# A change to a kernel

A Trainium2 kernel in raw Bass. Each change is traced through the code before it is run; then its result is given, and at the end why.

## The inputs

From the reference program:

~~~python
D_MODEL = 2048
BATCH = 1
SEQ = 256
DEPTH = 2
GRID_W = 64
CTX_LEN = 256
D_MIX = D_MODEL
SGU_WIDTH = D_MIX // 2
SGU_GROUPS = 8
SGU_GROUP_DIM = SGU_WIDTH // SGU_GROUPS
CHUNK = 128
ATTN_WIDTH = D_MIX - SGU_WIDTH
HEAD_DIM = 128
N_Q_HEADS = ATTN_WIDTH // HEAD_DIM
N_KV_HEADS = 2
KV_WIDTH = N_KV_HEADS * HEAD_DIM
Q_BLOCK = 128
ROPE_THETA = 10000.0
EPS = 1e-6
SPLIT_POINTS = (
    SGU_WIDTH,
    2 * SGU_WIDTH,
    3 * SGU_WIDTH,
    3 * SGU_WIDTH + ATTN_WIDTH,
    3 * SGU_WIDTH + ATTN_WIDTH + KV_WIDTH,
    3 * SGU_WIDTH + ATTN_WIDTH + 2 * KV_WIDTH,
)
KV_START = SPLIT_POINTS[3]
KV_END = SPLIT_POINTS[5]
D_IN = SPLIT_POINTS[5] + ATTN_WIDTH
DEPTH_2 = 4
N_MIXERS = 4
N_SSD = (DEPTH_2 + 3) // 4
N_FOX = (DEPTH_2 + 2) // 4
N_MLA = (DEPTH_2 + 1) // 4
N_S5 = DEPTH_2 // 4
ALPHA = (2.0 * DEPTH_2) ** 0.25
BETA = (8.0 * DEPTH_2) ** -0.25
LN_EPS = 1e-5
RMS_EPS = 1e-6
SSD_EXPAND = 2
SSD_D_INNER = SSD_EXPAND * D_MODEL
SSD_HEADDIM = 64
SSD_GROUPS = 8
def setup_inputs(seed=0):
    out = dict(first_inputs(seed))
    for name, value in second_inputs(seed + 1).items():
        if name != "x":
            out[name + "_2"] = value
    return out
def setup_inputs(seed=0):
    import zlib
    import numpy as np
    out = dict(_drawn_inputs(seed))
    spreads = {}
    factors = {'ctx': 5.32,
     'norm_w': 8.0,
     'b_mod': 6.511,
     'b_sgu': 8.0,
     'v_norm_w': 8.0,
     'q_norm_w': 8.0,
     'k_norm_w': 8.0,
     'ssd_conv_b_2': 200.0,
     'ssd_d_2': 200.0,
     'ssd_norm_w_2': 64.0,
     'mla_q_norm_2': 8.0,
     'mla_kv_norm_2': 8.0,
     's5_lambda_re_2': 64.0,
     's5_lambda_im_2': 64.0,
     's5_log_step_2': 64.0,
     's5_b_re_2': 64.0,
     's5_b_im_2': 64.0,
     's5_c_re_2': 64.0,
     's5_c_im_2': 64.0,
     's5_d_2': 8.0,
     's5_w_glu_2': 3.788,
     's5_b_glu_2': 64.0,
     'ssd_a_log_2': 2.813}
    for name, (base, spread) in spreads.items():
        noise = np.random.default_rng([zlib.crc32(name.encode()), seed]).standard_normal(out[name].shape)
        drawn = base * np.exp(spread * noise) if base else spread * noise
        out[name] = jnp.asarray(drawn.astype(out[name].dtype))
    for name, factor in factors.items():
        out[name] = (out[name] * factor).astype(out[name].dtype)
    return out
~~~

## The kernel

This version passes the check below. Parts that the changes do not touch are left out, as marked.

~~~python
import math
from contextlib import ExitStack
from dataclasses import dataclass, field
from typing import Any, Callable
import numpy as np
import concourse.bass as bass
from concourse import mybir
F32 = mybir.dt.float32
F32R = mybir.dt.float32r
I32 = mybir.dt.int32
ACT = mybir.ActivationFunctionType
ALU = mybir.AluOpType
# ... lines 13 to 15 left out
KT = D // P
T = 256
# ... lines 18 to 21 left out
CHUNK = 128
N_Q, N_KV = 8, 2
EPS_RMS, EPS_LN = 1e-6, 1e-5
# ... lines 25 to 38 left out
LATE_RING = 4
# ... lines 40 to 55 left out
    at, out = 0, {}
# ... lines 57 to 63 left out
    def __init__(self, sem, count=0):
        self.sem, self.count = sem, count
# ... lines 66 to 71 left out
        self.sem, self.base = sem, base
    def at(self, n):
        return self.base + n
class Order:
    def __init__(self, eng, sem):
        self.eng, self.sem, self.n = eng, sem, 0
    def step(self):
        self.n = self.n + 1
        return self.n
# ... lines 81 to 96 left out
    at, out = 0, {}
# ... lines 98 to 110 left out
LAYER_ORDER = [(name, i) for name in "kv" for i in range(N_KV)] \
# ... lines 112 to 173 left out
def sequence():
    first, out = first_units(), []
# ... lines 176 to 223 left out
class Block:
# ... lines 225 to 229 left out
    wait: Any = None
# ... lines 231 to 252 left out
def build(nc, ins, out):
    with ExitStack() as ctx:
# ... lines 255 to 268 left out
        norm_root = keep("norm_root", [P, T])
# ... lines 270 to 272 left out
        xT = keep("xT", [P, KT, T])
        act_hi_at = cursor[0]
        act_parts = keep("act_parts", [P, 2, 32 * T], F32R)
        act_hi, act_lo = act_parts[:, 0, :], act_parts[:, 1, :]
# ... lines 277 to 282 left out
        psum_all = ctx.enter_context(nc.psum_tensor("psum_all", [P, 8 * 512], F32))
        psum = [psum_all[:, i * 512:(i + 1) * 512] for i in range(8)]
        def param(name, a=0, b=None):
            lo, hi = PARAM_AT[name]
            return params[:, lo + a:(hi if b is None else lo + b)]
        def const(name, a=0, b=None):
            lo, hi = CONST_AT[name]
            return consts[:, lo + a:(hi if b is None else lo + b)]
# ... lines 291 to 313 left out
        def signal(name, n):
            if name not in signals:
                signals[name] = Signal(sem(name))
            return signals[name].take(n)
# ... lines 318 to 354 left out
        def split_hi(act, until):
            while split_at["act"] < min(until, N_SPLIT):
                n = split_at["act"]
                act.wait_ge(landed[n % RING], LANDED[n])
                act.activation(w_hi[:, n % RING, :], raw[:, n % RING, :], ACT.Copy).then_inc(hi_ready, 1)
                split_at["act"] = n + 1
        def split_lo(dve, until):
            while split_at["dve"] < min(until, N_SPLIT):
                n = split_at["dve"]
                dve.wait_ge(hi_ready, n + 1)
                dve.tensor_tensor(w_lo[:, n % RING, :], raw[:, n % RING, :], w_hi[:, n % RING, :].bitcast(F32),
                                  ALU.subtract).then_inc(lo_ready, 1)
                split_at["dve"] = n + 1
        def flow(blocks, banks=4, late=0, tensor_side=None, scalar_early=None, vector_side=None,
# ... lines 369 to 399 left out
            def tile_at(block, kk):
                first, at = [piece for piece in block.pieces if piece[0] <= kk][-1]
                return divmod(at + kk - first, UNIT_TILES)
            def multiply(pe, block, tiles, g):
# ... lines 404 to 410 left out
                sums = block.shape(block.bank) if block.shape else block.bank
                for kk in tiles:
# ... lines 413 to 415 left out
                    if block.wait:
                        block.wait(pe, kk)
# ... lines 418 to 450 left out
            def add_halves(dve, block, end):
# ... lines 452 to 454 left out
                dve.reduce_sum(norm_root[:, :], block.both.rearrange("p v t -> p t v"), AX_X).then_inc(halves_added, 1)
            def taken_by(g, taker):
                return isinstance(blocks[g], Block) and blocks[g].taker == taker
            def scalar(act):
# ... lines 459 to 462 left out
                for g in range(opened, slots):
# ... lines 464 to 470 left out
                    if taken_by(g, "act"):
# ... lines 472 to 475 left out
                        blocks[g].take(act, norm_root[:, :] if blocks[g].wide else blocks[g].bank).then_inc(taken["act"], 1)
# ... lines 477 to 528 left out
        def load_tokens(sp):
            sp.dma_start(xT[:, :, :], ins["x"]).then_inc(tokens_landed, 16)
# ... lines 531 to 540 left out
        def prepare_scalar(act):
            wait_inputs(act)
            act.wait_ge(zeros_written, 1)
            cond = param("cond").rearrange("p (k v) -> p k v", v=2)
# ... lines 545 to 562 left out
        def mod_copy(act, rows, panel):
# ... lines 564 to 566 left out
            act.activation(rows[panel % len(rows)][:, :], psum[6 + panel % 2], ACT.Copy).then_inc(mod_rows_ready, 1)
# ... lines 568 to 576 left out
        def early_modulate(dve, q):
            dve.wait_ge(mod_turned, q + 1)
            cols = slice(4 * q, 4 * q + 4)
            out, bias = (x.rearrange("p (h c v) -> p h c v", h=2, v=2)[:, :, cols, :].rearrange("p h b v -> p b h v")
                         for x in (modulation[:, 0:4 * KT], param("b_mod", 0, 4 * KT)))
            sums = psum[5][:, 0:16].rearrange("p (b h v) -> p b h v", h=2, v=2)
            dve.tensor_tensor(out, sums, bias, ALU.add).then_inc(mod_added, 1)
            dve.wait_ge(mod_added, q + 1)
            m = modulation[:, 2 * KT:4 * KT].rearrange("p (b v) -> p b v", v=2)[:, cols, :]
            for v in range(2):
                last = dve.scalar_tensor_tensor(out=m[:, :, v], in0=m[:, :, v], scalar=1.0,
                                                in1=param("norm_w", 4 * q, 4 * q + 4), op0=ALU.add, op1=ALU.mult)
            last.then_inc(modulated.sem, 1)
            dve.wait_ge(modulated.sem, modulated.at(q + 1))
        def mod_scale(dve, layer, panels_added):
            dve.wait_ge(mod_added, panels_added)
            m = modulation[:, layer * 96:(layer + 1) * 96].rearrange("p (b v) -> p b v", v=2)
            for v in range(2):
                dve.scalar_tensor_tensor(out=m[:, KT:2 * KT, v], in0=m[:, KT:2 * KT, v], scalar=1.0,
                                         in1=param("norm_w", layer * KT, (layer + 1) * KT),
# ... lines 597 to 606 left out
        def late_loads(pool):
# ... lines 608 to 617 left out
            pool.dma_start(xT[:, :, :], ins["x"]).then_inc(ctx_landed, 16)
# ... lines 619 to 648 left out
        def late_mod_add(dve, layer, in_layer, p):
# ... lines 650 to 652 left out
            out, bias = (x.rearrange("p (k v) -> p v k", v=2)[:, 0:n, :]
                         for x in (modulation[:, a:a + 16], param("b_mod", a, a + 16)))
            sums = psum[6 + p % 2][:, 0:8 * n].rearrange("p (v k) -> p v k", v=n)
            dve.tensor_tensor(out, sums, bias, ALU.add).then_inc(mod_added, 1)
        late_scales = signal("late_scales", 1)
        def late_add(dve, i):
# ... lines 659 to 662 left out
            for m in (2 * i, 2 * i + 1):
                k, done = m % KT, late_sums_before(m)
                dve.wait_ge(late_landed[m % LATE_RING], 16 * (m // LATE_RING + 1))
                for v in range(n):
                    sums, unit = late_sums[p % 2][v], late_units[:, m % LATE_RING, :]
                    if k == 0:
                        dve.tensor_scalar(sums, unit, s_late[:, k, v:v + 1], None, ALU.mult).then_inc(late_summed, 1)
                    else:
                        dve.wait_ge(late_summed, done - n + v + 1)
                        dve.scalar_tensor_tensor(out=sums, in0=unit, scalar=s_late[:, k, v:v + 1], in1=sums,
# ... lines 673 to 688 left out
        root0 = [norm_root, at_work("norm_root1", [P, T], 70)]
        early_squared, early_stats = signal("tiles_squared", 8), signal("tiles_summed", 2)
        early_rooted, early_scaled = signal("tiles_rooted", 2), signal("tiles_scaled", 2)
# ... lines 692 to 694 left out
        class Hand:
            first_slot, counts, opened = 0, (), 0
            def attach(self, first_slot, blocks):
                self.first_slot, self.counts = first_slot, [block.count for block in blocks]
# ... lines 699 to 708 left out
            def begin_scalar(self, act, split):
                pass
            def begin_vector(self, dve, split):
                pass
        class Affine(Hand):
            def affine(self, pairs):
                self.pairs = pairs
                n = {engine: sum(part[2] == engine for pair in pairs for part in pair[1]) for engine in ("act", "dve")}
                self.whole = {"act": signal("tiles_whole", n["act"]), "dve": signal("tiles_whole_too", n["dve"])}
                self.high, self.low = signal("tiles_high", len(pairs)), signal("tiles_low", len(pairs))
            def wait_whole(self, eng, i):
                for engine, done in self.whole.items():
                    n = sum(part[2] == engine for pair in self.pairs[:i + 1] for part in pair[1])
                    if n:
                        eng.wait_ge(done.sem, done.at(n))
            def whole_scalar(self, act, i):
                src, parts = self.pairs[i][:2]
                for j, (scale, shift, engine) in enumerate(parts):
                    if engine == "act":
                        act.activation(src[:, j, :], src[:, j, :], ACT.Identity, scale=scale, bias=shift) \
                           .then_inc(self.whole["act"].sem, 1)
            def whole_vector(self, dve, i):
                src, parts = self.pairs[i][:2]
                for j, (scale, shift, engine) in enumerate(parts):
                    if engine == "dve":
                        dve.tensor_scalar(src[:, j, :], src[:, j, :], scale, shift, ALU.mult, ALU.add) \
                           .then_inc(self.whole["dve"].sem, 1)
            def make_high(self, act, i):
                self.wait_whole(act, i)
                act.activation(self.pairs[i][2], self.pairs[i][0], ACT.Copy).then_inc(self.high.sem, 1)
            def make_low(self, dve, i):
                src, _, hi, lo = self.pairs[i]
                self.wait_whole(dve, i)
                dve.wait_ge(self.high.sem, self.high.at(i + 1))
                dve.tensor_tensor(lo, src, hi.bitcast(F32), ALU.subtract).then_inc(self.low.sem, 1)
            def make_parts(self, act, ready, split, out=True):
                n = len(self.pairs)
                for i in range(n):
                    ready(act, i)
                    self.whole_scalar(act, i)
                    if out and i != 1:
                        self.make_high(act, max(i - 1, 0))
                    split(i)
                if out:
                    self.make_high(act, n - 1)
        def pair_of(a, first, k):
            return a[:, (first + k) * T:(first + k + 2) * T].rearrange("p (k t) -> p k t", t=T)
        def tile_of(a, first, k, width, offset):
            at = (first + k) * width + offset
            return a[:, at:at + T]
        class LayerNorm(Affine):
# ... lines 760 to 782 stand in the diff
                if k < 2:
                    pe.wait_ge(self.squares_added.sem, self.squares_added.at(3))
                pe.wait_ge(self.squared.sem, self.squared.at(max(k + 1, 12)))
                return pe.matmul(self.var, const("over_d"), self.d[:, k, :], start=(k == 0), stop=(k == KT - 1))
            def tensor(self, pe, r):
                if r == 9:
# ... lines 789 to 795 stand in the diff
                if b in range(1, 8) or b in range(9, KT - 1):
                    acc = self.acc[b // 8][:, :]
                    pool.wait_ge(taken["dve"], self.counts[b])
                    n = b - 1 - b // 8
                    if b % 8 > 1:
                        pool.wait_ge(self.added.sem, self.added.at(n))
                    pool.tensor_tensor(acc, acc if b % 8 > 1 else xT[:, b - 1, :], xT[:, b, :], ALU.add) \
                        .then_inc(self.added.sem, 1)
                d = self.d
                steps = {12: [(d[:, 0:4, :], d[:, 4:8, :], 8)],
                         13: [(d[:, 0:4, :], d[:, 8:12, :], 12), (d[:, 0:2, :], d[:, 2:4, :], 12)]}
                for n, (to, of, squares) in enumerate(steps.get(r, ()), r - 12):
                    pool.wait_ge(self.squared.sem, self.squared.at(squares))
                    if n:
                        pool.wait_ge(self.squares_added.sem, self.squares_added.at(n))
                    pool.tensor_tensor(to, to, of, ALU.add).then_inc(self.squares_added.sem, 1)
            def square(self, act, a, end):
                act.wait_ge(self.centred.sem, self.centred.at(end))
                act.activation(self.d[:, a:end, :], self.d[:, a:end, :], ACT.Square).then_inc(self.squared.sem, end - a)
            def scalar(self, act, r):
                if r == 10:
                    act.wait_ge(self.half_summed.sem, self.half_summed.at(1))
# ... lines 818 to 823 stand in the diff
                dve.wait_ge(self.half_ready.sem, self.half_ready.at(1))
                dve.wait_ge(taken["dve"], self.counts[end - 1])
                dve.tensor_tensor(self.d[:, a:end, :], xT[:, a:end, :],
                                  self.half[:, :].unsqueeze(1).broadcast_to([P, end - a, T]), ALU.subtract) \
                   .then_inc(self.centred.sem, end - a)
            def vector(self, dve, r):
                if r in self.at:
                    self.centre(dve, *self.at[r])
            def begin_tensor(self, pe):
# ... lines 833 to 846 stand in the diff
                   .then_inc(self.shifted.sem, 1)
            def scale(self, dve, p):
                x = xT[:, 2 * p:2 * p + 2, :]
# ... lines 850 to 886 stand in the diff
                                                      for v in range(2)], pair_of(act_hi, 0, 2 * k), pair_of(act_lo, 0, 2 * k))
                             for k in range(KT)])
            opened = 3 * QUARTERED
            def sum_squares(self, pe, v):
                for k in range(KT):
                    if k % 4 == 0:
                        pe.wait_ge(early_squared.sem, early_squared.at(4 * v + k // 4 + 1))
                    last = pe.matmul(psum[4 + v][:, 0:T], const("over_d"), sq0[v][:, k, :], start=(k == 0),
                                     stop=(k == KT - 1))
                last.then_inc(early_stats.sem, 1)
            def open_tensor(self, pe, piece):
                for m, (q, k) in enumerate(EARLY_UNITS):
                    mod_multiply(pe, m)
                    if m in (2, 8):
                        self.sum_squares(pe, m // 8)
                    if q and k == 1:
                        mod_turn(pe, early_rows, q - 1)
                    if q and k in range(4, 4 + 2 * QUARTERED, 2):
                        piece(QUARTERED * (q - 1) + (k - 4) // 2)
                mod_turn(pe, early_rows, 3)
            def open_scalar(self, act, split_to):
                for v, src in enumerate((xT, ctxT)):
                    act.wait_ge((tokens_landed, context_landed)[v], 16)
                    for c in range(4):
                        act.activation(sq0[v][:, 4 * c:4 * c + 4, :], src[:, 4 * c:4 * c + 4, :], ACT.Square) \
                           .then_inc(early_squared.sem, 1)
                for v in range(2):
                    act.wait_ge(early_stats.sem, early_stats.at(v + 1))
                    act.activation(root0[v][:, :], psum[4 + v][:, 0:T], ACT.Sqrt, bias=const("eps_rms")) \
                       .then_inc(early_rooted.sem, 1)
                for q in range(4):
                    mod_copy(act, early_rows, q)
                    split_to(2 * q + 1)
                    act.wait_ge(early_scaled.sem, early_scaled.at(2))
                    act.wait_ge(modulated.sem, modulated.at(q + 1))
                    for k in range(4 * q, 4 * q + 4):
                        self.whole_scalar(act, k)
                        if k > 4 * q:
                            self.make_high(act, k - 1)
                    self.make_high(act, 4 * q + 3)
                    split_to(2 * q + 2)
            def open_vector(self, dve, split_to):
                ordered = order["vector"]
                for v, src in enumerate((xT, ctxT)):
                    dve.wait_ge(early_rooted.sem, early_rooted.at(v + 1))
# ... lines 932 to 938 left out
                for q in range(4):
                    early_modulate(dve, q)
                    for k in range(4 * q, 4 * q + 4):
# ... lines 942 to 944 left out
                        else:
                            self.make_low(dve, k - 1)
                    self.make_low(dve, 4 * q + 3)
                    split_to(2 * q + 2)
            def wait_tile(self, pe, k):
                pe.wait_ge(self.low.sem, self.low.at(k + 1))
        class SecondInput(Affine):
            def __init__(self, sum_bank, root_bank):
                self.sums = psum[sum_bank][:, 0:8].rearrange("p (c j) -> p c j", j=2)
                self.rows = psum[root_bank].rearrange("p (v t) -> p v t", v=2)
                self.sq = [at_work(f"layer_sq_{s}", [P, 2, T], 70 + 2 * s) for s in range(2)]
                self.cols, self.acc = at_work("layer_cols", [P, 12], 74), at_work("layer_acc", [P, 2, T], 76)
                self.tmp = at_work("layer_tmp", [P, KT, T], 16)
                self.squared, self.summed = signal("tiles_squared", KT), signal("tiles_summed", 1)
                self.added = signal("ln_added", KT - 2)
                self.spread, self.inverted = signal("ln_spread", 1), signal("ln_root_ready", 1)
                self.rooted, self.turned = signal("tiles_rooted", 1), signal("ln_root_spread", 1)
                self.scaled = signal("tiles_scaled", KT)
                self.affine([((ctxT if v else self.tmp)[:, k:k + 2, :],
                              [(mod_col(1, KT + i, v), mod_col(1, i, v),
                                "dve" if i % 2 and (v or k == 0) else "act")
                               for i in (k, k + 1)], pair_of(act_hi, v * KT, k), pair_of(act_lo, v * KT, k))
                             for k in range(0, KT, 2) for v in range(2)])
            def square(self, act, b):
# ... lines 969 to 971 left out
                for v, x in enumerate((xT, ctxT)):
                    one = act.activation(self.sq[b % 2][:, v, :], x[:, b, :], ACT.Square)
                one.then_inc(self.squared.sem, 1)
            def gpsimd(self, pool, r):
                b = r - 1
                if b in range(1, KT - 1):
# ... lines 978 to 980 left out
                    pool.tensor_tensor(self.acc[:, :, :], self.acc[:, :, :] if b > 1 else self.sq[0][:, :, :],
# ... lines 982 to 985 left out
            def column_sums(self, pe, x, j):
                for c in range(4):
                    one = pe.matmul(self.sums[:, c, j:j + 1], x[:, c // 2, c % 2 * P:c % 2 * P + P],
                                    const("over_d", 0, 1), start=True, stop=True)
                return one
            def begin_tensor(self, pe):
                pe.wait_ge(self.added.sem, self.added.at(KT - 2))
                self.column_sums(pe, self.acc, 0)
# ... lines 994 to 1001 left out
            def begin_scalar(self, act, split):
                self.square(act, KT - 1)
                act.wait_ge(self.spread.sem, self.spread.at(1))
                act.activation(self.cols[:, 4:8], self.cols[:, 0:4], ACT.Sqrt, bias=const("eps_rms")) \
                   .then_inc(self.rooted.sem, 1)
                n = len(self.pairs)
                for i in range(n):
                    act.wait_ge(self.scaled.sem, self.scaled.at(i + 1))
                    self.whole_scalar(act, i)
                    if i != 2:
                        self.make_high(act, i if i < 2 else i - 1)
                    split(i // 2)
                self.make_high(act, n - 1)
            def scale(self, dve, i):
                k, v = i // 2 * 2, i % 2
                y = (ctxT if v else self.tmp)[:, k:k + 2, :]
                dve.tensor_tensor(y, (xT, ctxT)[v][:, k:k + 2, :],
                                  self.rows[:, v, :].unsqueeze(1).broadcast_to([P, 2, T]), ALU.mult) \
                   .then_inc(self.scaled.sem, 1)
            def begin_vector(self, dve, split):
                dve.wait_ge(self.summed.sem, self.summed.at(1))
                dve.reduce_sum(self.cols[:, 0:4], self.sums, AX_X).then_inc(self.spread.sem, 1)
# ... lines 1024 to 1026 left out
                n = len(self.pairs)
                for i in range(n + 2):
                    if i < n:
                        self.scale(dve, i)
                    if 0 < i <= n:
                        dve.wait_ge(self.scaled.sem, self.scaled.at(i))
                        self.whole_vector(dve, i - 1)
                    if i >= 2:
                        self.make_low(dve, i - 2)
                        split((i - 2) // 2)
            def wait_tile(self, pe, k):
                pe.wait_ge(self.low.sem, self.low.at(k // 2 * 2 + 2))
        class Tokens(Hand):
            def __init__(self):
                self.high, self.low = signal("tiles_high", KT), signal("tiles_low", KT)
            def split_high(self, act, b):
                act.wait_ge(taken["dve"], self.counts[b])
                act.activation(tile_of(act_hi, 0, b, T, 0), xT[:, b, :], ACT.Copy).then_inc(self.high.sem, 1)
            def split_low(self, dve, b):
                dve.wait_ge(self.high.sem, self.high.at(b + 1))
                dve.tensor_tensor(tile_of(act_lo, 0, b, T, 0), xT[:, b, :], tile_of(act_hi, 0, b, T, 0).bitcast(F32),
                                  ALU.subtract).then_inc(self.low.sem, 1)
            def wait_tile(self, pe, k):
                pe.wait_ge(self.low.sem, self.low.at(k + 1))
# ... lines 1051 to 1056 left out
            def begin_scalar(self, act, split):
                self.split_high(act, KT - 1)
            def begin_vector(self, dve, split):
                self.split_low(dve, KT - 1)
        class LayerSlots:
            def __init__(self, lead, lag, turn):
                at = self.at = {block: g + lead for g, block in enumerate(LAYER_ORDER)}
                n = self.n_in = len(LAYER_ORDER) + lead
                def by_slot(first, behind):
                    return {at[first, i] + behind: i for i in range(16) if (first, i) in at}
# ... lines 1067 to 1080 left out
        def layer_flow(layer, before, behind):
# ... lines 1082 to 1103 left out
            if last:
                y_hi, y_lo = (a[:, KT * T:2 * KT * T].rearrange("p (k t) -> p k t", t=T) for a in (act_hi, act_lo))
                p_bank, s_bank = (6, 7), 4
            else:
                y_hi, y_lo = (a[:, :].rearrange("p (k t) -> p k t", t=TT) for a in (act_hi, act_lo))
                p_bank, s_bank = (2, 3), 2
            H, G = N_Q, SGU_GROUPS
# ... lines 1111 to 1244 left out
            def exponential(act, h):
# ... lines 1246 to 1252 left out
                for tile in range(2 if not last else 0):
                    one = act.activation(probs[1][:, tile, :], psum[4][:, tile * T:tile * T + T], ACT.Exp,
                                         bias=s[:, 10 + tile:11 + tile], scale=s[:, 2 + tile:3 + tile],
# ... lines 1256 to 1262 left out
            def scalar_early(act, g):
# ... lines 1264 to 1267 left out
                if g in at_slot.k_root:
# ... lines 1269 to 1272 left out
                    act.activation(root[:, :], psum[4], ACT.Sqrt, bias=const("eps_rms")).then_inc(k_rooted.sem, 1)
                if g in at_slot.v_copy:
                    j = at_slot.v_copy[g]
                    act.wait_ge(v_turned.sem, v_turned.at(j + 1))
                    act.activation(v_t[:, j, :], psum[2], ACT.Copy).then_inc(v_copied.sem, 1)
                if g in at_slot.q_rope:
# ... lines 1279 to 1282 left out
                    act.activation(stat[h % 2][:, 16:16 + chunks], psum[5][:, T:T + chunks], ACT.Sqrt,
                                   bias=const("eps_rms"), scale=1.0 / P).then_inc(q_rooted.sem, 1)
# ... lines 1285 to 1319 left out
            def head_split_high(act, h):
                act.wait_ge(gated.sem, gated.at(h + 1))
                act.activation(y_hi[:, 8 + h, :], zb[:, h, :], ACT.Copy).then_inc(head_high.sem, 1)
            def s_split_high(act, i):
                act.wait_ge(s_gated.sem, s_gated.at(i + 1))
                act.activation(y_hi[:, i, :], u[:, i, :], ACT.Copy).then_inc(s_high.sem, 1)
# ... lines 1326 to 1379 left out
            def s_finish(dve, i):
# ... lines 1381 to 1385 left out
                bias = b_sgu[:, i, :].unsqueeze(1).broadcast_to([P, chunks, CHUNK])
# ... lines 1387 to 1511 left out
            blocks = [Block(KT, TT if name in "kv" else width, both, takes[name](i),
                            wait=None if (name, i) != LAYER_ORDER[0] else before.wait_tile,
# ... lines 1514 to 1564 left out
        def s5_coefficients_scalar(act, part):
            if part == 0:
                act.activation(s5_step[:, :], param("log_step"), ACT.Exp).then_inc(s5_stepped.sem, 1)
# ... lines 1568 to 1572 left out
        def s5_coefficients_vector(dve, part):
            ordered = order["vector"]
            phase, growth, co_re, co_in, lam_r, lam_i = (x[:, :] for x in s5_table)
            step, re, im, t0, t1, t2, t3, half, sine, e1, big = (
# ... lines 1577 to 1644 left out
        def s5_lam_copy(act):
            act.wait_ge(s5_lam_turned.sem, s5_lam_turned.at(1))
            act.activation(s5_lam_stage, psum[3][0:S5_STATE_TILES, 0:2 * P], ACT.Copy).then_inc(s5_lam_copied.sem, 1)
        def s5_make_matrices(pool):
# ... lines 1649 to 1669 left out
            for k in range(KT):
# ... lines 1671 to 1692 left out
                pool.tensor_tensor(co_s, co_s, m3[:, :], ALU.subtract).then_inc(ordered.sem, 1)
# ... lines 1694 to 1700 left out
                pool.tensor_tensor(v_im, v_im, m1[:, :], ALU.subtract).then_inc(s5_made.sem, 1)
# ... lines 1702 to 1704 left out
        def ssd():
            H, G, HG = SSD_HEADS, SSD_GROUPS, SSD_HEADS // SSD_GROUPS
# ... lines 1707 to 1727 left out
            soft, ready, turned = signal("dt_soft", 1), signal("decays_ready", 1), signal("decays_turned", 1)
            tapped, convolved = signal("conv_tapped", 3 * len(convs)), signal("conv_done", len(convs))
            names = ("seg_landed", "cb", "cb_masked", "x_turned", "shifted", "decayed", "weighted", "inputs", "y", "skipped")
            seg_landed, cb_ready, cb_masked, x_turned, shifted, decayed, weighted, inputs, y_ready, skipped = (
                signal("ssd_" + n, {"seg_landed": 16 * G, "shifted": 3 * G, "decayed": 2 * G, "weighted": 2 * G}.get(n, G)) for n in names)
            gated, squared, summed = (signal("ssd_" + n, 4 * G) for n in ("gated", "squared", "summed"))
            rooted, scaled, high, low = (signal("tiles_" + n, G) for n in ("rooted", "scaled", "high", "low"))
# ... lines 1735 to 1763 left out
            def tensor_side(pe, slot):
                if slot == 4:
                    pe.wait_ge(ready.sem, ready.at(1))
# ... lines 1767 to 1803 left out
            def soften_dt(act):
                ordered = order["scalar"]
                act.wait_ge(taken["act"], blocks[0].count)
                act.activation(x[r, :], dt_raw[r, :], ACT.Identity, bias=param("dt_bias")[r, :]).then_inc(ordered.sem, 1)
# ... lines 1808 to 1813 left out
            def take_columns(act):
# ... lines 1815 to 1817 left out
                act.activation(dt_cols[:, :, :], ps[:, 3:5, :], ACT.Copy).then_inc(order["scalar"].sem, 1)
# ... lines 1819 to 1828 left out
            def shift(act, g, part):
                if part == 0:
                    act.wait_ge(seg_landed.sem, seg_landed.at(16 * g + 16))
                for j in ((0, 1, 2), (3, 4, 5), (6, 7))[part]:
                    for k in range(3):
                        s = seg[:, j, k * P:(k + 1) * P]
                        one = act.activation(s, s, ACT.Relu, bias=src_cum[:, g * HG + j, k:k + 1], scale=-1.0)
                one.then_inc(shifted.sem, 1)
            def decay(act, g, half):
                act.wait_ge(shifted.sem, shifted.at(3 * g + 2 + half))
                s = seg[:, 4 * half:4 * half + 4, :]
                act.activation(s, s, ACT.Exp, scale=-1.0).then_inc(decayed.sem, 1)
            def scalar_early(act, slot):
# ... lines 1842 to 1853 left out
                for g in root_at.get(slot, ()):
                    act.wait_ge(summed.sem, summed.at(4 * g + 4))
                    if g:
                        act.wait_ge(scaled.sem, scaled.at(g))
                    act.activation(root[:, :], psum[7][:, 0:T], ACT.Sqrt, bias=const("eps_rms")).then_inc(rooted.sem, 1)
                for g in split_at.get(slot, ()):
                    act.wait_ge(scaled.sem, scaled.at(g + 1))
# ... lines 1861 to 1867 left out
            def decays(dve, step):
# ... lines 1869 to 1875 left out
                else:
# ... lines 1877 to 1888 left out
                    dve.tensor_scalar(red[r, 1, :], acs[r, 0, :], acs[r, 0, P - 1:P], None, ALU.subtract) \
                       .then_inc(ready.sem, 1)
# ... lines 1891 to 1903 left out
            def weigh(dve, g, half):
                dve.wait_ge(decayed.sem, decayed.at(2 * g + 1 + half))
# ... lines 1906 to 1909 left out
            def vector_side(dve, slot):
# ... lines 1911 to 1947 left out
                for g in scale_at.get(slot, ()):
# ... lines 1949 to 1957 left out
                    one.then_inc(scaled.sem, 1)
                for g in split_at.get(slot, ()):
                    dve.wait_ge(high.sem, high.at(g + 1))
                    cols = slice(g % 4 * 4, g % 4 * 4 + 4)
                    dve.tensor_tensor(y_lo[g // 4][:, cols, :], z_place(g)[:, :, :], y_hi[g // 4][:, cols, :].bitcast(F32),
                                      ALU.subtract).then_inc(low.sem, 1)
            def gpsimd_side(pool):
                pool.wait_ge(ready.sem, ready.at(1))
# ... lines 1966 to 1972 left out
            def take_conv(block):
                def take(act, ps):
# ... lines 1975 to 1978 left out
                    act.activation(conv_acc[i % 2][:, :], ps, ACT.Identity, scale=conv_col(block, 3),
                                   bias=param("conv_b", b, b + 1))
                    return act.activation(conv_x[i % 2][:, :], ps, ACT.Copy)
                return take
            def take_z(k):
                def take(act, ps):
                    if k // 4 in (2, 3):
                        act.wait_ge(low.sem, low.at(k // 4 - 1))
# ... lines 1987 to 1993 left out
            def wait_result(pe, kk):
                if kk % 4 == 0:
                    pe.wait_ge(low.sem, low.at(kk // 4 + 1))
            blocks = []
            for kind, n in SSD_ORDER:
                take = take_dt if kind == "dt" else take_z(n) if kind == "z" else take_conv((kind, n))
                blocks.append(Block(KT, T, act_rhs(T), take, wait=None if blocks else tokens_in.wait_tile,
# ... lines 2001 to 2023 left out
        class CausalHeads:
# ... lines 2025 to 2075 left out
            def copy(self, act, h):
# ... lines 2077 to 2079 left out
                act.activation(self.probs_t[h % 2][:, :], psum[6][:, 0:T + P], ACT.Copy).then_inc(self.p_copied.sem, 1)
            def split_high(self, act, h):
                act.wait_ge(self.gated.sem, self.gated.at(h + 1))
                act.activation(self.y_hi[:, h, :], self.y[:, h, :], ACT.Copy).then_inc(self.high.sem, 1)
# ... lines 2084 to 2134 left out
        def fox():
# ... lines 2136 to 2139 left out
            x, e, t, cum, low = (at_work(f"f_{n}", [P, T], 38 + i) for i, n in enumerate(("x", "e", "t", "cum", "min")))
# ... lines 2141 to 2183 left out
            def scalar_early(act, g):
# ... lines 2185 to 2190 left out
                if g == lead + 7:
                    act.wait_ge(turned.sem, turned.at(1))
                    act.activation(query_cum[:, :, :], psum[7][:, 0:2 * H].rearrange("p (c h) -> p c h", c=2),
                                   ACT.Copy).then_inc(query_ready.sem, 1)
                heads.scalar_steps(act, g)
                for h in heads.heads_at("copy_v", g):
# ... lines 2197 to 2199 left out
                    act.activation(v_t[h % 2][:, :], psum[5][:, 0:T], ACT.Copy).then_inc(v_copied.sem, 1)
            def decays(dve, step):
# ... lines 2202 to 2206 left out
                else:
                    log1p(ordered, dve, cum[r, :], e[r, :], t[r, :], 3)
                    dve.tensor_scalar(low[r, :], x[r, :], 0.0, None, ALU.min).then_inc(ordered.sem, 1)
                    dve.wait_ge(ordered.sem, ordered.step())
                    dve.tensor_tensor(t[r, :], low[r, :], cum[r, :], ALU.subtract).then_inc(ordered.sem, 1)
# ... lines 2212 to 2267 left out
            for name, h in FOX_ORDER:
                take = take_f if name == "f" else take_z(h) if name == "z" else take_part(parts[name], h)
                blocks.append(Block(KT, T, act_rhs(T), take, wait=None if blocks else norms[0].wait_tile, wide=True))
# ... lines 2271 to 2275 left out
        def mla():
# ... lines 2277 to 2299 left out
            stats, scaled = signal("tiles_summed", 2), signal("tiles_scaled", 2)
            high, low_ready = signal("tiles_high", 2), signal("tiles_low", 2)
# ... lines 2302 to 2354 left out
            def norm_root_of(act, n):
                act.wait_ge(stats.sem, stats.at(n + 1))
                act.activation(root[n][:, :], psum[3][:, 0:T], ACT.Sqrt, bias=const("eps_rms")).then_inc(rooted.sem, 1)
            def norm_weight(n, b):
                return param(("mla_q_norm", "mla_kv_norm")[n], b, b + 1)
            def norm_high(act, n):
                act.wait_ge(scaled.sem, scaled.at(n + 1))
# ... lines 2362 to 2381 left out
            def angles(dve):
# ... lines 2383 to 2392 left out
                dve.tensor_scalar(turns[:, :], turns[:, :], ROUND, None, ALU.subtract).then_inc(ordered.sem, 1)
# ... lines 2394 to 2400 left out
            def norm_scale(dve, n):
# ... lines 2402 to 2405 left out
                dve.tensor_tensor(part, part, root[n][:, :].unsqueeze(1).broadcast_to([P, 4, T]), ALU.mult) \
                   .then_inc(scaled.sem, 1)
# ... lines 2408 to 2465 left out
            def wait_latent(n):
                def wait(pe, kk):
                    if kk == 0:
                        pe.wait_ge(low_ready.sem, low_ready.at(n + 1))
                return wait
# ... lines 2471 to 2499 left out
            for name, h in MLA_ORDER:
                if name == "lat":
                    blocks.append(Block(KT, T, act_rhs(T), take_into(lat[:, h, :]),
                                        wait=None if blocks else norms[1].wait_tile))
# ... lines 2504 to 2507 left out
                elif name == "q_pe":
                    blocks.append(Block(4, T, latent(0), take_into(q_pe[:, h, :]), wait=wait_latent(0)))
                elif name == "v":
                    blocks.append(Block(8, TT, None, take_values(h), products=multiply_values))
                else:
                    n = 0 if name == "q" else 1
                    blocks.append(Block(4, T, latent(4 * n), take_pair(q if name == "q" else k, h), wait=wait_latent(n)))
# ... lines 2515 to 2519 left out
        def s5():
# ... lines 2521 to 2623 left out
            def turn_angles(act, k):
# ... lines 2625 to 2633 left out
                act.activation(frac[:, :, :], turn[:, :, :], ACT.Copy, bias=ROUND).then_inc(rounded.sem, 1)
                act.wait_ge(rounded.sem, rounded.at(2 * k + 1))
                act.activation(frac[:, :, :], frac[:, :, :], ACT.Copy, bias=-ROUND).then_inc(rounded.sem, 1)
# ... lines 2637 to 2653 left out
            def take_now(act, k):
# ... lines 2655 to 2657 left out
                act.activation(now[k % 2][:, :], psum[2][:, 0:32], ACT.Copy).then_inc(now_ready.sem, 1)
            def split_high(act, k):
                act.wait_ge(summed.sem, summed.at(k + 1))
                act.activation(u[:, k, :], u[:, k, :], ACT.Gelu_apprx_tanh).then_inc(whole.sem, 1)
                act.wait_ge(whole.sem, whole.at(k + 1))
                act.activation(halves[1][0][:, k, :], u[:, k, :], ACT.Copy).then_inc(y_high.sem, 1)
            def high_out(act, b):
                act.wait_ge(gated.sem, gated.at(b + 1))
                act.activation(halves[0][0][:, b, :], glu[:, b, :], ACT.Copy).then_inc(high2.sem, 1)
# ... lines 2667 to 2679 left out
            def evolve(dve, k):
# ... lines 2681 to 2694 left out
                dve.tensor_tensor(vc[:, :, :], vc[:, :, :], vd[:, :, :], ALU.subtract).then_inc(ordered.sem, 1)
# ... lines 2696 to 2764 left out
            def take_fraction(pool, k):
                pool.wait_ge(rounded.sem, rounded.at(2 * k + 2))
                pool.tensor_tensor(frac[:, :, :], frac[:, :, :], turn[:, :, :], ALU.subtract).then_inc(fraction.sem, 1)
# ... lines 2768 to 2783 left out
            def wait_y(b):
                def wait(pe, kk):
# ... lines 2786 to 2789 left out
                return wait
            def wait_out(pe, kk):
                pe.wait_ge(low2.sem, low2.at(kk + 1))
            blocks = [Block(KT, T, act_rhs(T), (take_u if name == "u" else take_z)(k),
                            wait=None if (name, k) != S5_ORDER[0] else norms[2].wait_tile) for name, k in S5_ORDER]
            blocks = halves_first(blocks, lead)
            blocks += halves_first([Block(KT, T, act_rhs(T, first=KT), take_glu(b), wait=wait_y(b) if b in (0, 2) else None,
# ... lines 2797 to 2806 left out
        def _(sp):
# ... lines 2808 to 2812 left out
            for kind, u in SEQUENCE:
                if kind == "early":
# ... lines 2815 to 2820 left out
                    half = slice(q % 2 * 512, q % 2 * 512 + 512)
# ... lines 2822 to 2829 left out
                if kind == "lead":
                    half = slice(n // 2 % 2 * 512, n // 2 % 2 * 512 + 512)
# ... lines 2832 to 2837 left out
            for c in range(4):
                sp.wait_ge(norms[3].whole["act"].sem, norms[3].whole["act"].at(4 * c + 4))
                sp.dma_start(out[:, 4 * c:4 * c + 4, :], xT[:, 4 * c:4 * c + 4, :]).then_inc(written, 16)
# ... lines 2841 to 2857 left out
def constants():
# ... lines 2859 to 2872 left out
    parts = dict(
# ... lines 2874 to 2878 left out
        eps_ln=col(EPS_LN), half_pi=col(math.pi / 2), token=np.tile(np.arange(T), (P, 1)),
# ... lines 2880 to 2882 left out
def lay_out(a):
# ... lines 2884 to 2886 left out
    parts = dict(
# ... lines 2888 to 2892 left out
        ln_g=fm(a["ln_g_2"]), ln_b=fm(a["ln_b_2"]),
# ... lines 2894 to 2950 left out
~~~

## The check

Each version is built for the chip and then run in the instruction-level simulator with its race detector on. The run must end, and the outputs must be finite and agree with the reference within bounds. A version can fail by a data race, a semaphore race, a deadlock, NaN or inf, wrong values, a read of memory that it has not written, or a refusal by the build. The simulator fills memory that was never written with NaN and refuses most reads of bytes that still belong to an earlier tile.

## Change 1, to the kernel above

~~~diff
--- before.py
+++ after.py
@@ -760,25 +760,36 @@
             def __init__(self, n, mean_bank, var_bank, out=True):
                 self.sums, self.var = [psum[mean_bank][:, i * T:i * T + T] for i in range(2)], psum[var_bank][:, 0:T]
                 self.d = at_work(f"ln_d{n}", [P, KT, T], 0)
+                self.n_quick = 2 if out else 0
                 self.half, self.mean, self.off = (at_work(f"ln_{name}{n}", [P, T], 48 + i)
                                                   for i, name in enumerate(("half", "mean", "off")))
                 self.acc = [at_work(f"ln_acc{n}_{i}", [P, T], 51 + i) for i in range(2)]
                 self.added, self.squares_added = signal("ln_added", 13), signal("ln_squares_added", 3)
                 self.half_summed, self.half_ready = signal("ln_half_summed", 1), signal("ln_half_ready", 1)
                 self.centred, self.squared = signal("ln_centred", KT), signal("tiles_squared", KT)
-                self.means, self.vars, self.spread = signal("ln_means", 1), signal("tiles_summed", 1), signal("ln_spread", 1)
+                self.means, self.vars, self.spread = signal("ln_means", 2), signal("tiles_summed", 1), signal("ln_spread", 1)
                 self.rooted = signal("tiles_rooted", 1)
-                self.shifted, self.scaled = signal("ln_shifted", KT // 2), signal("tiles_scaled", KT // 2)
+                self.shifted = signal("ln_shifted", KT // 2)
+                self.quick_scaled = signal("tiles_scaled", self.n_quick)
+                self.scaled = signal("tiles_scaled", KT // 2 - self.n_quick // 2)
+                self.quick_high, self.quick_low = signal("tiles_high", self.n_quick), signal("tiles_low", self.n_quick)
                 self.at = {10: (0, 4), 11: (4, 8), 12: (8, 12), 13: (12, 13), 14: (13, 14), 15: (14, 15)}
                 self.affine([(xT[:, k:k + 2, :], [(param("ln_g", n * KT + i, n * KT + i + 1),
                                                    param("ln_b", n * KT + i, n * KT + i + 1), "act") for i in (k, k + 1)],
-                              pair_of(act_hi, 0, k), pair_of(act_lo, 0, k)) for k in range(0, KT, 2)])
+                              pair_of(act_hi, 0, k), pair_of(act_lo, 0, k)) for k in range(self.n_quick, KT, 2)])
+                self.gain, self.bias = (lambda k: param("ln_g", n * KT + k, n * KT + k + 1),
+                                        lambda k: param("ln_b", n * KT + k, n * KT + k + 1))
+                self.quick_whole = signal("tiles_whole", self.n_quick)
                 self.out = out
+            def attach(self, first_slot, blocks):
+                super().attach(first_slot, blocks)
+                blocks[-1].wait = self.inside
             def sum(self, pe, half):
                 pe.wait_ge(self.added.sem, self.added.at((7, 13)[half]))
-                one = pe.matmul(self.sums[half], const("over_d"), self.acc[half][:, :], start=True, stop=not half)
                 if not half:
-                    one.then_inc(self.half_summed.sem, 1)
+                    pe.matmul(self.sums[0], const("over_d"), self.acc[0][:, :], start=True, stop=True) \
+                      .then_inc(self.half_summed.sem, 1)
+                pe.matmul(self.sums[1], const("over_d"), self.acc[half][:, :], start=not half, stop=False)
             def sum_squares(self, pe, k):
                 if k < 2:
                     pe.wait_ge(self.squares_added.sem, self.squares_added.at(3))
@@ -789,7 +800,10 @@
                     self.sum(pe, 0)
                 if r == 15:
                     self.sum(pe, 1)
-                    for k in (0, 1, 12, 13, 14):
+                    self.sum_squares(pe, 13)
+            def inside(self, pe, kk):
+                if kk == KT // 2:
+                    for k in (0, 1, 12):
                         self.sum_squares(pe, k)
             def gpsimd(self, pool, r):
                 b = r - 1
@@ -818,6 +832,8 @@
                     act.activation(self.half[:, :], self.sums[0], ACT.Copy, scale=2.0).then_inc(self.half_ready.sem, 1)
                 if r - 1 in self.at:
                     self.square(act, *self.at[r - 1])
+                if r == 14:
+                    act.activation(self.mean[:, 0:1], const("eps_ln"), ACT.Sqrt)
                 if r == 15:
                     self.square(act, *self.at[15])
             def centre(self, dve, a, end):
@@ -833,14 +849,31 @@
                 pe.wait_ge(taken["dve"], self.counts[KT - 1])
                 pe.matmul(self.sums[1], const("over_d"), xT[:, KT - 1, :], start=False, stop=True) \
                   .then_inc(self.means.sem, 1)
+                self.sum_squares(pe, KT - 2)
                 self.sum_squares(pe, KT - 1).then_inc(self.vars.sem, 1)
             def begin_scalar(self, act, split):
                 self.square(act, KT - 1, KT)
+                act.wait_ge(self.means.sem, self.means.at(1))
+                act.activation(self.mean[:, :], self.sums[1], ACT.Copy).then_inc(self.means.sem, 1)
                 act.wait_ge(self.spread.sem, self.spread.at(1))
                 act.activation(norm_root[:, :], norm_root[:, :], ACT.Sqrt, bias=const("eps_ln")).then_inc(self.rooted.sem, 1)
-                def ready(act, p):
-                    act.wait_ge(self.scaled.sem, self.scaled.at(p + 1))
-                self.make_parts(act, ready, split, self.out)
+                for k in range(self.n_quick):
+                    act.wait_ge(self.quick_scaled.sem, self.quick_scaled.at(k + 1))
+                    act.activation(tile_of(act_hi, 0, k, T, 0), xT[:, k, :], ACT.Identity, bias=self.bias(k)) \
+                       .then_inc(self.quick_high.sem, 1)
+                n, first = len(self.pairs), self.n_quick // 2
+                for i in range(n):
+                    act.wait_ge(self.scaled.sem, self.scaled.at(i + 1))
+                    self.whole_scalar(act, i)
+                    if self.out and i != 3:
+                        self.make_high(act, i if i < 3 else i - 1)
+                    split(first + i)
+                if self.out:
+                    self.make_high(act, n - 1)
+                for k in range(self.n_quick):
+                    act.wait_ge(self.quick_low.sem, self.quick_low.at(self.n_quick))
+                    act.activation(xT[:, k, :], xT[:, k, :], ACT.Identity, bias=self.bias(k)) \
+                       .then_inc(self.whole["act"].sem, 1)
             def shift(self, dve, p):
                 x = xT[:, 2 * p:2 * p + 2, :]
                 dve.tensor_tensor(x, x, self.mean[:, :].unsqueeze(1).broadcast_to([P, 2, T]), ALU.subtract) \
@@ -850,37 +883,53 @@
                 dve.wait_ge(self.shifted.sem, self.shifted.at(p + 1))
                 dve.tensor_tensor(x, x, norm_root[:, :].unsqueeze(1).broadcast_to([P, 2, T]), ALU.mult) \
                    .then_inc(self.scaled.sem, 1)
+            def quick_scale(self, dve, k):
+                dve.wait_ge(self.shifted.sem, self.shifted.at(k // 2 + 1))
+                dve.scalar_tensor_tensor(out=xT[:, k, :], in0=xT[:, k, :], scalar=self.gain(k), in1=norm_root[:, :],
+                                         op0=ALU.mult, op1=ALU.mult).then_inc(self.quick_scaled.sem, 1)
+            def quick_rest(self, dve, k):
+                dve.wait_ge(self.quick_high.sem, self.quick_high.at(k + 1))
+                dve.scalar_tensor_tensor(out=tile_of(act_lo, 0, k, T, 0), in0=xT[:, k, :], scalar=self.bias(k),
+                                         in1=tile_of(act_hi, 0, k, T, 0).bitcast(F32), op0=ALU.add, op1=ALU.subtract) \
+                   .then_inc(self.quick_low.sem, 1)
             def begin_vector(self, dve, split):
                 ordered = order["vector"]
                 self.centre(dve, KT - 1, KT)
                 dve.wait_ge(self.means.sem, self.means.at(1))
-                dve.scalar_tensor_tensor(out=self.mean[:, :], in0=self.half[:, :], scalar=0.5, in1=self.sums[1],
-                                         op0=ALU.mult, op1=ALU.add).then_inc(ordered.sem, 1)
-                dve.wait_ge(ordered.sem, ordered.step())
-                dve.tensor_tensor(self.off[:, :], self.mean[:, :], self.half[:, :], ALU.subtract).then_inc(ordered.sem, 1)
+                dve.tensor_tensor(self.off[:, :], self.sums[1], self.half[:, :], ALU.subtract).then_inc(ordered.sem, 1)
                 dve.wait_ge(ordered.sem, ordered.step())
                 dve.tensor_tensor(self.off[:, :], self.off[:, :], self.off[:, :], ALU.mult).then_inc(ordered.sem, 1)
                 dve.wait_ge(ordered.sem, ordered.step())
                 dve.wait_ge(self.vars.sem, self.vars.at(1))
                 dve.tensor_tensor(norm_root[:, :], self.var, self.off[:, :], ALU.subtract).then_inc(self.spread.sem, 1)
-                for p in range(2):
-                    self.shift(dve, p)
+                dve.wait_ge(self.means.sem, self.means.at(2))
+                self.shift(dve, 0)
                 dve.wait_ge(self.rooted.sem, self.rooted.at(1))
                 dve.reciprocal(norm_root[:, :], norm_root[:, :]).then_inc(ordered.sem, 1)
                 dve.wait_ge(ordered.sem, ordered.step())
-                pieces = KT // 2
-                for p in range(pieces + 1):
+                for k in range(self.n_quick):
+                    self.quick_scale(dve, k)
+                first, pieces = self.n_quick // 2, KT // 2
+                if first:
+                    self.shift(dve, 1)
+                for k in range(self.n_quick):
+                    self.quick_rest(dve, k)
+                for p in range(first, pieces + 1):
                     if p < pieces:
                         self.scale(dve, p)
-                    if p + 2 < pieces:
-                        self.shift(dve, p + 2)
-                    if p >= 2 and self.out:
-                        self.make_low(dve, p - 2)
-                    split(p)
+                    if p + 1 < pieces:
+                        self.shift(dve, p + 1)
+                    if self.out and p >= 2 and p != 5:
+                        self.make_low(dve, p - 2 if p < 5 else p - 3)
+                    split(5 if p == 4 else p)
                 if self.out:
-                    self.make_low(dve, pieces - 1)
+                    self.make_low(dve, pieces - 1 - first)
             def wait_tile(self, pe, k):
-                pe.wait_ge(self.low.sem, self.low.at(k // 2 + 1))
+                if k < self.n_quick:
+                    pe.wait_ge(self.quick_low.sem, self.quick_low.at(k + 1))
+                else:
+                    i = (k - self.n_quick) // 2
+                    pe.wait_ge(self.low.sem, self.low.at(i + 1))
         class FirstInput(Affine):
             def __init__(self):
                 self.affine([(tmp0_both[:, :, k, :], [(mod_col(0, KT + k, v), mod_col(0, k, v), ("act", "dve")[v])
~~~

### Trace

1. The diff, hunk by hunk.
- `__init__`: `n_quick` is 2 or 0; `means` takes 2; `scaled` is split into `quick_scaled` and `scaled`; `quick_high`, `quick_low`, `quick_whole` are new; the pairs start at `n_quick`; `attach` sets `blocks[-1].wait = self.inside`; `sum` writes `sums[0]` and `sums[1]`, both in `psum[mean_bank]`.
- `tensor`: slot 15 sums square 13 only; `inside` sums 0, 1, 12 into `var`.
- `scalar`: a Sqrt into `mean[:, 0:1]` at `r == 14`.
- `begin_tensor`, `begin_scalar`: square 14 moves here; ScalarE copies `sums[1]` into `mean`; new loops; a late bias pass on `xT` tiles 0 and 1 that increments `whole["act"]`.
- `begin_vector`, `wait_tile`: `off` comes from `sums[1]`; `quick_scale`, `quick_rest`; a new loop over p.

2. Which bytes do the sums hold? `psum[mean_bank]` is 512 fp32 columns, 2 KiB, one bank. `sums[0]` is columns 0 to 255 and `sums[1]` columns 256 to 511, on all 128 partitions. The flags are consistent: at `r == 9` `sums[0]` is written with `start=True`, then `sums[1]` with `start=True`, which clears the bank's written-bits and keeps the data of `sums[0]`. Slot 15 and `begin_tensor` add onto `sums[1]` with `start=False`, giving acc0 + acc1 + tile 15, the whole mean.

3. Is the new `sums[1]` matmul at `r == 9` ordered against the copy of `sums[0]`? TensorE issues the `sums[0]` matmul with `.then_inc(self.half_summed.sem, 1)` and then `pe.matmul(self.sums[1], ..., start=not half, stop=False)`, which carries no increment. ScalarE at `r == 10` waits `half_summed.at(1)` and reads `self.sums[0]`. That wait covers the first matmul only. The second writes the same bank on the same quadrants, and no printed wait covers it. The Trainium skill, page "PSUM — Partial Sum Buffer", states that two engines on one bank and quadrant at once collide even on disjoint columns. An indirect order would need ScalarE, before its slot-10 read, to learn of a later TensorE increment, directly or through a chain of waits. The `flow` lines that place the takes and hooks are left out, so this fault is possible and not proven.

4. Are the two new readers of `sums[1]` ordered? ScalarE: `act.wait_ge(self.means.sem, self.means.at(1))`, then `act.activation(self.mean[:, :], self.sums[1], ACT.Copy)`. VectorE: `dve.wait_ge(self.means.sem, self.means.at(1))`, then `dve.tensor_tensor(self.off[:, :], self.sums[1], self.half[:, :], ALU.subtract)`. Both are released by the same matmul. VectorE's wait on `means.at(2)` comes three instructions after its read. ScalarE's preceding wait is `centred.at(16)`, signalled by `centre`, which comes before VectorE's read. ScalarE's wait on `spread.at(1)` comes after its copy. Neither read follows the other, and every line between is printed. The same page counts a ScalarE read against a VectorE read of one bank and quadrant as a collision. In the old code VectorE alone read `sums[1]`. This is an unordered PSUM bank pair by construction, in each of the norms.

5. Can `means` be met by different increments? The value base+1 comes only from TensorE, since ScalarE's increment follows its own wait on base+1. Base+2 is then ScalarE's copy, and `shift` waits for it before reading `mean`. Closed by `dve.wait_ge(self.means.sem, self.means.at(2))`.

6. The Sqrt at `r == 14` writes `mean[:, 0:1]`, which the copy in `begin_scalar` overwrites. It has no increment of its own. Between them ScalarE waits `centred.at(15)`, `centred.at(16)` and `means.at(1)`; none is raised by the Sqrt. Later ScalarE squares do feed `squared`, but `means.at(1)` comes from a matmul whose TensorE waits reach `squared.at(14)` through `sum_squares(pe, 13)`. Square 13 is issued at `r == 15` via `self.at[14]`, after the Sqrt, so a chain through a later ScalarE completion exists. A weak suspicion at most.

7. The `var` group. The new order is 13, 0, 1, 12, 14, 15, and `start=(k == 0)` is unchanged, in a line cut short by the listing: `start=(k == 0), stop=(k == KT - 1)`. If slot 15's hook runs before `inside`, then on a chip square 13 goes in with `start=False` onto whatever the bank holds, and k = 0 then clears the bits and overwrites it: tile 13 is lost from the variance, one sixteenth of the sum. If the hook runs after the last block's product, the order is 0, 1, 12, 13 and the sum is right. The placing of `tensor(pe, r)` is left out. A stale read or wrong values is possible here.

8. Counts with `out=True`. Pairs k = 2, 4, ..., 14 give n = 7, first = 1. `scaled` takes 8 − 1 = 7, and `scale` runs for p = 1 to 7. `shift` runs 0, 1, then p + 1 = 2 to 7: 8 increments. `make_high`: i = 0, 1, 2 give 0, 1, 2; i = 3 is skipped; i = 4, 5, 6 give 3, 4, 5; the tail gives 6. `make_low`: p = 2, 3, 4 give 0, 1, 2; p = 5 is skipped; p = 6, 7, 8 give 3, 4, 5; the tail gives 8 − 1 − 1 = 6. At p = 2, low 0 needs high 0, which needs `scaled.at(1)`, raised at p = 1. At p = 8, low 5 needs high 5, made at i = 6 after `scaled.at(7)` from p = 7. No cycle among these waits.

9. `whole["act"]` is taken for 14 increments but receives 16, the last two from the late bias pass; `quick_whole` is taken on the same name for 2 directly after, so the total stays 16 if `take` hands out consecutive ranges, a part that is left out. The late pass waits `quick_low.at(2)` before rewriting `xT`, which orders it after `quick_rest`. `quick_scaled` and `scaled` share "tiles_scaled" and are raised in order: 2, then 7.

10. With `out=False`, first = 0: `shift(0)`, then p = 0 scales pair 0 and shifts pair 1, up to 8 each. The store waits `whole["act"].at(4 * c + 4)`, up to 16, and 8 pairs of two give 16. `split(5 if p == 4 else p)` asks for one unit early; the `split` callbacks are not printed.

11. Arithmetic: `off` = mean − half, as before; hi = x·g·r + b, lo = (x·g·r + b) − hi. `quick_rest` reads `act_hi` as F32 with both inputs from partition 0, and the PSUM read of `off` is a single PSUM input, which is legal.

12. Weighing. Step 3 comes first in program order and is possible; step 7 depends on lines left out; step 4 is an unordered same-bank pair on printed lines, whatever the schedule. The bank conflicts of steps 3 and 4 rank first, and the forecast is a data race on `psum[mean_bank]`, with a variance fault from step 7 as the next candidate.

Verdict before the run: it fails with a data race (chance of passing: 30 in 100).

### Result

The version failed with a data race.

~~~text
PsumBankConflict: PSUM bank conflict (core 0): Activation READ(psum_all) and the earlier DVE READ(psum_all) both use PSUM bank 6, partitions 0-31, and nothing orders them: the earlier instruction is DVE instruction #1634 and engine Activation is only synchronized with DVE instructions through #1633.
Prior Instruction I-23576 : DVE TensorTensor wait:S[ln_means]>=1 out=[dt.float32@ln_off0_11366_set:[[256, 128], [1, 256]]] in=[dt.float32@psum_all_set+3328:[[4096, 128], [1, 256]], dt.float32@ln_half0_11364_set:[[256, 128], [1, 256]]] op=AluOpType.subtract  update:S[vector_order]++1
Current Instruction I-22817 : ACT Activation wait:S[ln_means]>=1 out=[dt.float32@ln_mean0_11365_set:[[256, 128], [1, 256]]] in=[dt.float32@psum_all_set+3328:[[4096, 128], [1, 256]], 0, 1, 0] func=ActivationFunctionType.Copy  update:S[ln_means]++1
~~~

## Trying a fix

Step 4 found it. In bank 6 ScalarE's copy of `sums[1]` into `ln_mean0` and VectorE's subtract into `ln_off0` (DVE #1634) both wait only `ln_means` >= 1; Activation knows DVE through #1633. VectorE should read the SBUF copy, after count 2. Step 3's uncovered second matmul is mended too, by moving `half_summed`.

~~~diff
--- before.py
+++ after.py
@@ -788,7 +788,8 @@
                 pe.wait_ge(self.added.sem, self.added.at((7, 13)[half]))
                 if not half:
-                    pe.matmul(self.sums[0], const("over_d"), self.acc[0][:, :], start=True, stop=True) \
-                      .then_inc(self.half_summed.sem, 1)
-                pe.matmul(self.sums[1], const("over_d"), self.acc[half][:, :], start=not half, stop=False)
+                    pe.matmul(self.sums[0], const("over_d"), self.acc[0][:, :], start=True, stop=True)
+                one = pe.matmul(self.sums[1], const("over_d"), self.acc[half][:, :], start=not half, stop=False)
+                if not half:
+                    one.then_inc(self.half_summed.sem, 1)
             def sum_squares(self, pe, k):
                 if k < 2:
@@ -896,6 +897,6 @@
                 ordered = order["vector"]
                 self.centre(dve, KT - 1, KT)
-                dve.wait_ge(self.means.sem, self.means.at(1))
-                dve.tensor_tensor(self.off[:, :], self.sums[1], self.half[:, :], ALU.subtract).then_inc(ordered.sem, 1)
+                dve.wait_ge(self.means.sem, self.means.at(2))
+                dve.tensor_tensor(self.off[:, :], self.mean[:, :], self.half[:, :], ALU.subtract).then_inc(ordered.sem, 1)
                 dve.wait_ge(ordered.sem, ordered.step())
                 dve.tensor_tensor(self.off[:, :], self.off[:, :], self.off[:, :], ALU.mult).then_inc(ordered.sem, 1)
~~~

ScalarE becomes the only reader of `sums[1]`, and VectorE reads `mean` after the copy's increment, with the same values. No cycle arises: the copy needs only `centred` and the TensorE increment, both independent of `off`. `half_summed` still rises once, now after both matmuls. The remaining risks are the variance order of step 7 and later readers of `xT` tiles 0 and 1, whose bias pass is late; both rest on left-out lines. Passing is likelier than not. Chance of passing: 77 in 100.

The patched version passed the check.

The run confirms that `off` can be taken from `mean` once `means.at(2)` holds; the patched version was not run on a chip. This cures the fault: `sums[1]` keeps one reader. It gives up starting the subtract before the copy is done, and leaves the later `means.at(2)` wait redundant. Moving `half_summed` also makes slot 10's copy wait for the second matmul; no run tested that hunk alone, so its need is not proven.

## Why change 1 failed

The deciding rule is that of the Trainium skill's page "PSUM — Partial Sum Buffer", as step 4 applies it. In the passing kernel VectorE was the only reader of `sums[1]`; ScalarE's slot-10 read of `sums[0]` in the same bank came before VectorE's `half_ready` wait. Where the reads overlap on a chip, that page reports `PSUM_COLLISION`, status 1004 and mostly wrong read data.

The trace in hindsight. Step 4 decided it: same pair, same `means.at(1)` wait. Step 7 is false in "in a line cut short by the listing": the matmul line with `start=(k == 0), stop=(k == KT - 1)` is printed whole. Step 7 also gives the order 13, 0, 1, 12, 14, 15 as fact, though the place of the slot-15 hook is left out; the patched version keeps these lines and gives values within the bounds, which speaks for 0, 1, 12, 13, since the other order would lose tile 13. Step 6 leaves out ScalarE's wait on `centred.at(14)` at `r == 15`, which does not change its conclusion. Steps 3, 7, 9 and 10 rested on left-out lines. The first run reported step 4's pair, not step 3's; whether step 3's pair would fail alone was not run. The patched version keeps the `var` order, the `r == 14` Sqrt and the `whole["act"]` counts, so steps 6, 7 and 9 were no fault for the check.

To carry over. When a change gives a PSUM bank and quadrant a second user on another engine, reads and disjoint columns included, check that one access is ordered after the other's completion, directly or through a chain of waits; a shared wait on the producing matmul leaves ScalarE and VectorE unordered in the same bank and quadrant.
